# A change to a kernel

A Trainium2 kernel in raw Bass. Each change is traced through the code before it is run; then its result is given, and at the end why.

## The inputs

From the reference program:

~~~python
D_MODEL = 2048
BATCH = 1
SEQ = 256
DEPTH = 1
MIX_WIDTH = D_MODEL
HEAD_DIM = 128
ATTN_WIDTH = MIX_WIDTH // 2
ATTN_HEADS = ATTN_WIDTH // HEAD_DIM
POOL_WIDTH = MIX_WIDTH - ATTN_WIDTH
POOL_WINDOWS = (2, 4, 8, 16)
POOL_GROUPS = len(POOL_WINDOWS)
POOL_GROUP_WIDTH = POOL_WIDTH // POOL_GROUPS
IN_WIDTH = 3 * ATTN_WIDTH + POOL_WIDTH
MOBA_BLOCK = 256
MOBA_TOPK = 3
Q_CHUNK = 64
REL_BUCKETS = 32
REL_MAX_DIST = 1024
D_FF = 256 * ((8 * D_MODEL // 3 + 255) // 256)
CONV_WIDTH = 3
EPS = 1e-6
NEG = -1e30
DEPTH_2 = 2
N_META = 16
GRID_W = 64
EPS_2 = 1e-5
N_EVEN = (DEPTH_2 + 1) // 2
N_ODD = DEPTH_2 // 2
SSD_HEAD_DIM = 64
SSD_WIDTH = D_MODEL
SSD_HEADS = SSD_WIDTH // SSD_HEAD_DIM
SSD_GROUPS = 8
SSD_STATE = 128
SSD_GN = SSD_GROUPS * SSD_STATE
SSD_CONV = 5
SSD_CONV_CH = SSD_WIDTH + 2 * SSD_GN
CHUNK = 128
CONV_WIDTH_2 = D_MODEL
CONV_KERNEL = 31
IN_E = sum(IN_E_SIZES)
OUT_E = SSD_WIDTH + CONV_WIDTH_2
NA_HEAD_DIM = 64
NA_WIDTH = D_MODEL
NA_KH = 8
NA_KW = 16
def setup_inputs(seed=0):
    out = dict(first_inputs(seed))
    for name, value in second_inputs(seed + 1).items():
        if name != "x":
            out[name + "_2"] = value
    return out
def setup_inputs(seed=0):
    import zlib
    import numpy as np
    out = dict(_drawn_inputs(seed))
    spreads = {}
    factors = {'attn_norm_g': 3.832,
     'q_norm_g': 8.0,
     'k_norm_g': 8.0,
     'ffn_norm_g': 3.633,
     'conv_b': 7.642,
     'e_norm_g_2': 3.909,
     'e_conv_b_2': 3.938,
     'e_ssd_norm_g_2': 6.029,
     'e_dw_b_2': 8.0,
     'e_ln_g_2': 8.0,
     'e_ln_b_2': 8.0,
     'o_norm_g_2': 8.0,
     'o_rpb_2': 8.0,
     'final_norm_g_2': 22.183,
     'e_D_2': 64.0}
    for name, (base, spread) in spreads.items():
        noise = np.random.default_rng([zlib.crc32(name.encode()), seed]).standard_normal(out[name].shape)
        drawn = base * np.exp(spread * noise) if base else spread * noise
        out[name] = __import__('jax').numpy.asarray(drawn.astype(out[name].dtype))
    for name, factor in factors.items():
        out[name] = (out[name] * factor).astype(out[name].dtype)
    return out
~~~

## The kernel

This version passes the check below. Parts that the changes do not touch are left out, as marked.

~~~python
from contextlib import ExitStack
import concourse.bass as bass
import numpy as np
from concourse import mybir
P = 128
D = 2048
KT = D // P
META = 16
SEQ = 256
TOK = META + SEQ
HEADS = 8
FF = 5632
# ... lines 13 to 18 stand in the diff
NPAIR = 16
TAPS = 31
BK = (P, P, TOK - 2 * P)
NK, NR, NC, NS = 176, 88, 40, 44
# ... lines 23 to 30 left out
ADD, SUB, MUL, MAX = ALU.add, ALU.subtract, ALU.mult, ALU.max
PHASES = {
    "pin": (4, 4, 2), "qkv": (4, 12, 6), "mix": (8, 4, 2), "up": (44, 4, 2), "down": (8, 12, 2),
    "dt": (1, 4, 1), "xbc": (1, 8, 4), "ssd": (3, 24, 12), "ssd6": (1, 12, 6), "ssd7": (1, 4, 2), "glu": (8, 12, 6), "outa": (4, 8, 4),
    "outb": (8, 4, 2), "na": (16, 8, 4), "naout": (8, 4, 2),
}
def first(phase, what):
    n = 0
    for name, shape in PHASES.items():
        if name == phase:
            return n
        n += shape[0] * shape[what]
    raise KeyError(phase)
# ... lines 44 to 58 left out
class Slot:
    def __init__(self, phase, i, j, k, pair, add):
        self.phase, self.i, self.j, self.k, self.pair, self.add = phase, i, j, k, pair, add
    def at(self, per, extra):
        n = per * self.add + extra
        return self.pair * (2 * per) + n if not isinstance(self.pair, int) else 2 * per * self.pair + n
# ... lines 65 to 69 left out
def program(nc, io):
    ctx = ExitStack()
    with ctx:
        base = 16512
        arena = [base]
        def at(name, cols, dtype=F32, offset=None):
            size = 2 if dtype == BF16 else 4
            shape, n = [P, cols], cols * size
            if offset is None:
                offset = arena[0]
# ... lines 80 to 87 stand in the diff
        LINES = 3 * 16
        th, tl = xhl[:, LINES:LINES + KT * SEQ], xhl[:, LINES + KT * SEQ:LINES + 2 * KT * SEQ]
        Y = arena[0]
        Y2 = Y + FT * SEQ * 4
        arena[0] = Y2 + FT * SEQ * 4 + 256
        vec = at("vec", NVEC)
# ... lines 94 to 120 stand in the diff
        qk = at("qk", 512, F32, b + 12288)
        qkn = at("qkn", 512, F32, b + 14336)
# ... lines 123 to 127 left out
        xsq = [at(f"xsq{n}", 8 * TOK, F32, (Y, Y2)[n]) for n in range(2)]
        sc = at("sc", 384, F32, U)
        pts = at("pts", 384, F32, U + 1536)
        sm = at("sm", 8, F32, U + 3072)
        yah = at("yah", KT * TOK, F32R, Y)
        yal = at("yal", KT * TOK, F32R, Y + 17408)
        zb = at("zb", KT * TOK, F32, Y + 34816)
        uc = at("uc", KT * TOK, F32, Y + 52224)
        ybh = at("ybh", KT * TOK, F32R, Y + 52224)
        ybl = at("ybl", KT * TOK, F32R, Y + 34816)
        w = Y + 69632
        s0 = Y + 34816
# ... lines 140 to 151 left out
        pad5 = [at(f"pad5{n}", TOK + 4, F32, (s0 + 51712, s0 + 52832, s0 + 54016, U + 2624)[n]) for n in range(4)]
        ea = at("ea", 8, F32, s0 + 53952)
        acs = at("acs", TOK, F32, U)
        dtr = at("dtr", 3 * 64, F32, U + 1088)
        acsr = at("acsr", 3 * 64, F32, U + 1088 + 768)
        za = [nv, nt]
# ... lines 158 to 162 left out
        lsum = at("lsum", TOK, F32, w + 6656)
        lacc = at("lacc", TOK, F32, w + 8832)
# ... lines 165 to 172 stand in the diff
        qt = at("qt", SEQ, F32, n0 + 6144)
        kt_ = at("kt", 4 * 72, F32, n0 + 7168)
# ... lines 175 to 183 left out
        result = at("result", KT * SEQ, F32, n0 + 20480)
# ... lines 185 to 196 left out
        def sem(name):
            if name not in sems:
                sems[name] = ctx.enter_context(nc.semaphore(name))
            return sems[name]
        for s_ in range(RING):
            sem(f"raw_in{s_}")
        def chunk(phase, i, j):
            return i * PHASES[phase][1] + (first(phase, 1) + j)
        def turn(phase, i, j):
            return i * (PHASES[phase][1] // RING) + (first(phase, 1) + j) // RING
        def tile(phase, i, k):
            return i * PHASES[phase][2] + (first(phase, 2) + k)
        def pbank(phase, k):
            return bank[(first(phase, 2) + k) % 2]
        def wait_chunk_done(eng, phase, i, j):
# ... lines 212 to 217 stand in the diff
                self.begin()
            def begin(self, i=0, per=0, start=0):
# ... lines 220 to 231 left out
            def end(self, n=1):
                assert self.per in (0, self.k), f"{self.k} steps, not {self.per}"
                self.base += n * self.k
                self.begin()
        def tok(t, k, i, per, off, n, wide=TOK):
            if isinstance(i, int):
                o = (per * i + k) * wide + off
                return t[:, o:o + n]
            return t[:, bass.ds(i * (per * wide) + (k * wide + off), n)]
# ... lines 241 to 254 left out
        def _(sp):
            def load(phase, i, j, weights, tiles, k, off, width):
                s = j % RING
                sp.wait_ge(sem("lo_done"), chunk(phase, i, j) + 1)
# ... lines 259 to 261 left out
                sp.dma_start(raw[s][:, 0:width], src[:, off:off + width]).then_inc(sem(f"raw_in{s}"), 16)
            def stream(phase, weights, tiles, per_tile, width=CW, first_tile=0, between=()):
                n, chunks, _ = PHASES[phase]
                def body(i):
                    for j in range(chunks):
                        c = j % per_tile
                        wide = min(width, weights.shape[2] - c * width)
                        load(phase, i, j, weights, tiles, first_tile + j // per_tile, c * width, wide)
# ... lines 270 to 283 left out
            def x_load(q):
                part = slice(XPARTS[q] * TOK, XPARTS[q + 1] * TOK)
                sp.dma_start(x[:, part], io["x_tok"][:, part]).then_inc(sem(f"x_in{q}"), 16)
            sp.dma_start(raw[0][:, 0:2 * P], io["w_p"][0][:, 0:2 * P]).then_inc(sem("raw_first"), 16)
            x_load(1)
            sp.dma_start(raw[0][:, 2 * P:CW], io["w_p"][0][:, 2 * P:CW]).then_inc(sem("raw_in0"), 16)
# ... lines 290 to 294 left out
            sp.dma_start(onehot[0:33, :], io["c_onehot"][0:33, :]).then_inc(sem("onehot_in"), 16)
            for n in range(4, 10):
                pin_load(n)
            sp.dma_start(ident[:, :], io["c_ident"]).then_inc(sem("consts_in"), 16)
            sp.dma_start(corr[:, :], io["c_corr"]).then_inc(sem("consts_in"), 16)
            for n in range(10, 16):
                pin_load(n)
            for n in range(4):
                for j in range(12):
                    load("qkv", n, j, io["w_qkv"], 6, j // 2, (j % 2) * CW, CW)
                if n == 0:
                    sp.dma_start(vec[:, NFIRST:NVEC], io["vecs"][:, NFIRST:NVEC]).then_inc(sem("vec_in2"), 16)
                if n == 1:
                    for m in range(2):
# ... lines 309 to 315 stand in the diff
            with sp.Fori(2, 8) as i:
                for j in range(4):
                    load("mix", i, j, io["w_mix"], 2, j // 2, (j % 2) * CW, CW)
            def rpb_row(n):
                src = bass.AP(tensor=io["rpb"].tensor, offset=(4 + n) * P,
                              ap=[[15 * P, 2 * NPAIR], [0, 64], [1, P]])
                sp.dma_start(nrows[:, n].rearrange("h (q n) -> h q n", q=64),
                             src).then_inc(sem("nrows_out"), 16)
            rpb_row(0)
            stream("up", io["w_up"], 2, 2, between=((11, 1), (22, 2), (33, 3)))
            rpb_row(4)
            stream("down", io["w_down"], 2, 6)
            stream("dt", io["w_dt"], 1, 4, 512)
            stream("xbc", io["w_ssm"], 0, 2)
            stream("ssd", io["w_ssm"], 12, 2, first_tile=4)
            stream("ssd6", io["w_ssm"], 0, 2, first_tile=40)
            stream("ssd7", io["w_ssm"], 0, 2, first_tile=46)
            rpb_row(5)
# ... lines 334 to 339 stand in the diff
                for j in range(4):
                    load("na", i, j, io["w_na"], 4, j // 2, (j % 2) * CW, CW)
                sp.wait_ge(sem("chunk_done"), chunk("na", 0, 0) + RING)
                sp.wait_ge(sem("btr_free"), i * 2 + 2)
                for h in range(2):
                    for r in range(4):
                        rows = nrows[bass.ds(i * 2 + h, 1), 3 - r:7 - r, 55:55 + 32 * (P - 1)]
                        rows = rows.rearrange("a r (c n) -> c (a r) n", n=P - 1)[:, :, 0:48]
                        sp.dma_start(btr[32 * r:32 * r + 32, 192 * h:192 * h + 192].rearrange(
                            "c (r n) -> c r n", r=4), rows).then_inc(sem("btr_in"), 16)
                for j in range(4, 8):
                    load("na", i, j, io["w_na"], 4, j // 2, (j % 2) * CW, CW)
            for n, (tile_, half) in enumerate(((0, 0), (1, 0), (2, 0), (0, 1), (1, 1), (2, 1), (3, 0), (3, 1))):
                load("naout", n // 4, n % 4, io["w_naout"], 0, tile_, half * CW, CW)
            with sp.Fori(2, 8) as i:
                for j in range(4):
                    load("naout", i, j, io["w_naout"], 2, j // 2, (j % 2) * CW, CW)
            for n, (lo_, hi_) in enumerate(STORES):
                sp.wait_ge(sem("result_ready"), n + 1)
                o = slice(lo_ * SEQ, hi_ * SEQ)
                sp.dma_start(io["out"][:, o], result[:, o]).then_inc(sem("stored"), 16)
            sp.wait_ge(sem("stored"), 16 * len(STORES))
        @block.gpsimd
        def _(pool):
# ... lines 364 to 409 left out
            pool.wait_ge(sem("bank_free"), tile("pin", 3, 1) + 3)
# ... lines 411 to 462 left out
                        decay_rows(g + 1, 2 * k + 1)
# ... lines 464 to 471 stand in the diff
                    split("glu", i, j)
            with pool.Fori(0, 4) as i:
                for j in range(8):
                    split("outa", i, j)
# ... lines 476 to 482 stand in the diff
            for h in range(2):
                for b_ in range(2):
                    ins = G.memset(by_row(btm, (2 * h + b_) * NK, (0, NC)[b_], 4), 0.0)
            ins.then_inc(sem("meta_ready"), 1)
            pool.wait_ge(sem("meta_ready"), 1)
            with pool.Fori(0, NPAIR) as i:
                pool.wait_ge(sem("btr_in"), i * 128 + 128)
                pool.wait_ge(sem("btm_free"), i + 1)
                for h in range(2):
                    raw_ = btr[:, 192 * h:192 * h + 192].rearrange("p (r n) -> p r n", r=4)
                    for b_ in range(2):
                        m_ = cmask[:, 4 * NC * b_:4 * NC * (b_ + 1)].rearrange("p (r n) -> p r n", r=4)
                        from_ = raw_[:, :, (8, 0)[b_]:(8, 0)[b_] + NC]
                        ins = G.tensor_tensor(by_row(btm, (2 * h + b_) * NK, (4, 0)[b_], NC), from_, m_, ADD)
                    ins.then_inc(sem("btr_free"), 1)
        @block.scalar
        def _(act):
# ... lines 500 to 503 left out
            act.dma_start(vec[:, 0:NFIRST], io["vecs"][:, 0:NFIRST]).then_inc(sem("vec_in"), 16)
            act.dma_start(x[:, 0:XPARTS[1] * TOK], io["x_tok"][:, 0:XPARTS[1] * TOK]).then_inc(sem("x_in0"), 16)
            EXP_LN, SILU, EXP_TANH, SIGMOID = 6, 18, 0, 2
            table(EXP_LN)
            A = nc.scalar
            ch = Chain(act, "act_steps")
            def split(phase, i, j, lead=LEAD):
# ... lines 511 to 517 stand in the diff
                A.activation(tok(result, k, i, 2, 0, SEQ, SEQ), tok(x, k, i, 2, META, SEQ), ACT.Identity,
                             scale=vcol("g_final", k, i, 2)).then_inc(sem("gained"), 1)
            def square(src, k, n):
                act.wait_ge(sem("acc_done"), n + 1)
                A.activation(sq[:, k * TOK:k * TOK + TOK], src, ACT.Square).then_inc(sem("sq_done"), 1)
            def norm(n, from_=0):
# ... lines 524 to 526 left out
                A.activation(nt[:, from_:TOK], bank[2][:, from_:TOK], ACT.Ln, scale=1.0 / D,
                             bias=eps[:, e:e + 1]).then_inc(sem("ln_done"), 1)
                act.wait_ge(sem("ln_done"), n + 1)
                A.activation(nt[:, from_:TOK], nt[:, from_:TOK], ACT.Exp, scale=-0.5).then_inc(sem("r0_ready"), 1)
            def gate(out, src, func, ready, scale=1.0):
                A.activation(out, src, func, scale=scale).then_inc(sem(ready), 1)
            def residual(phase, ph):
                def body(i, last=False, begun=False):
                    for j in range(PHASES[phase][1]):
                        if not (last and j >= PHASES[phase][1] - LEAD) and not (begun and j == 0):
                            split(phase, i, j)
                        half = PHASES[phase][1] // 2
                        if j % half == half - 1:
                            k = j // half
                            evacuated(phase, i, k)
                            square(tok(x, k, i, 2, 0, TOK), k, i * 2 + (16 * ph + k))
                            if phase == "naout":
                                gained(i, k)
                if phase == "naout":
                    with act.Fori(2, 7) as i:
                        body(i)
                    body(7, last=True)
                elif phase == "down":
                    body(0, begun=True)
                    with act.Fori(1, 7) as i:
                        body(i)
                    table(EXP_LN)
                    body(7)
                else:
                    with act.Fori(2 if phase == "mix" else 0, 8) as i:
                        body(i)
# ... lines 558 to 564 stand in the diff
                    A.activation(th[:, n * SEQ:n * SEQ + SEQ], x[:, n * TOK + META:n * TOK + TOK], ACT.Identity,
                                 scale=vcol("g_attn", n)).then_inc(sem("xh_ready"), 1)
            def squares(q):
                m = 4 * (q % 2) * TOK
# ... lines 569 to 579 stand in the diff
                first_hi(j)
            scaled_hi(3)
# ... lines 582 to 593 left out
            def probs(h):
                act.wait_ge(sem("sc_ready"), h)
                A.activation(sc[:, 0:P], sc[:, 0:P], ACT.Exp, bias=sm[:, 0:1],
                             accum_out=sm[:, 2:3])
                A.activation(sc[:, P:384], sc[:, P:384], ACT.Exp, bias=sm[:, 1:2],
                             accum_out=sm[:, 3:4]).then_inc(sem("exp_done"), 1)
            def probs_out(h):
                act.wait_ge(sem("pt_done"), h)
                A.copy(pts[:, :], bank[5][:, 0:384]).then_inc(sem("pts_ready"), 1)
            def rsqrt(h):
                act.wait_ge(sem("vq_ready"), h)
                ch.link(A.activation(nq[:, :], vq[:, :], ACT.Ln))
                A.activation(nq[:, :], nq[:, :], ACT.Exp, scale=-0.5).then_inc(sem("r0q"), 1)
# ... lines 607 to 614 left out
            def qkv(i, before=True, pooled=False):
                for j in range(12):
# ... lines 617 to 621 left out
                    if jj == 4:
                        evacuated("qkv", i, 3 * m + 1)
                        A.activation(sqq[:, :], qk[:, :], ACT.Square).then_inc(sem("sqq_ready"), 1)
# ... lines 625 to 693 left out
            A.activation(dtb[0:64, :], dta[0:64, :], ACT.Exp, scale=-1.0).then_inc(sem("dt_exp"), 1)
# ... lines 695 to 861 left out
            def nprobs_out(i, h):
                act.wait_ge(sem("npt_done"), i * 2 + (h - 1))
                A.copy(nps[h][0:NR, :], bank[3 + 2 * h][0:NR, :]).then_inc(sem("nps_ready"), 1)
            def nvalues_in(i):
                act.wait_ge(sem("nvt_done"), i)
                A.copy(nvr[0:NR, :], bank[2][0:NR, :]).then_inc(sem("nvr_ready"), 1)
# ... lines 868 to 884 left out
            with act.Fori(1, NPAIR) as i:
                na(i, True)
            split("naout", 0, 0)
            nvalues_in(NPAIR)
            split("naout", 0, 1)
# ... lines 890 to 892 left out
            split("naout", 0, 2)
            nprobs_out(NPAIR, 0)
            nprobs_out(NPAIR, 1)
            split("naout", 0, 3)
            for n in range(4):
                split("naout", 1, n)
                evacuated("naout", n // 2, n % 2)
                square(tok(x, n % 2, n // 2, 2, 0, TOK), n % 2, 16 * 5 + n)
                gained(n // 2, n % 2)
            residual("naout", 5)
            norm(6, META)
        @block.tensor
# ... lines 905 to 914 stand in the diff
                wait_lo(pe, phase, i, j)
                s, pb_ = j % RING, to if to else pbank(phase, k)
# ... lines 917 to 925 stand in the diff
                if done:
                    ins.then_inc(sem("chunk_done"), 1)
            def ktiles(j, per=2, total=16, size=8):
                return range(j % per * size, min(total, (j % per + 1) * size))
            def stream_x(phase, i, j, off=0, n=TOK):
                product(phase, i, j, j // 2, xh, xl, ktiles(j), TOK, off, n, j % 2 == 0, j % 2 == 1)
            def stream_t(phase, i, j):
                product(phase, i, j, j // 2, th, tl, ktiles(j), SEQ, 0, SEQ, j % 2 == 0, j % 2 == 1)
            def norm(n, cols=TOK):
                T.matmul(bank[2][:, 0:cols], ones[:, :], acc[:, 0:cols], start=True,
                         stop=True).then_inc(sem("ss_done"), 1)
            def restart():
                for n in range(2):
                    T.transpose(bank[5][:, n * P:n * P + P], ident[:, :], ident[:, :])
            def pin_product(j, n, kts, done=True):
                product("pin", j // 4, j % 4, n % 2, th, tl, kts, SEQ, 0, SEQ, kts[0] == 0, kts[-1] == 15,
                        pin_bank[n], done)
            pe.wait_ge(sem("lo_first"), 1)
# ... lines 944 to 950 stand in the diff
                    T.matmul(bank[0][:, 0:SEQ], wl, th[:, o:o + SEQ], start=False, stop=False)
                else:
                    pin_product(0, 0, (kt,), kt == 7)
            for n in range(1, 4):
                pin_product(n, n, range(8))
            for kt in range(8, 16):
                pe.wait_ge(sem("xs_ready"), kt + 1)
                pin_product(4, 0, (kt,), kt == 15)
# ... lines 959 to 967 left out
            for n in range(4, 8):
                if n >= 6:
                    pe.wait_ge(sem("bank_free"), n - 3)
                for j in (2 * n, 2 * n + 1):
                    pin_product(j, n, ktiles(j))
# ... lines 973 to 990 left out
            def turn_values(h, i, k):
                pe.wait_ge(sem("bank_free"), tile("qkv", i, k) + 3)
# ... lines 993 to 1033 left out
            pe.wait_ge(sem("bank_free"), tile("mix", 0, 0) + 1)
            mixing(0, 0, range(8, 16), start=True)
            turn_values(8, 3, 5)
            pe.wait_ge(sem("bank_free"), tile("mix", 0, 1) + 1)
# ... lines 1038 to 1052 left out
            for j in range(4):
                if j % 2 == 0:
                    pe.wait_ge(sem("bank_free"), tile("mix", 2, j // 2) - 1)
                product("mix", 2, j, j // 2, fh, fl, ktiles(j), SEQ, 0, SEQ, j % 2 == 0, j % 2 == 1)
            with pe.Fori(3, 8) as i:
                for j in range(4):
                    if j % 2 == 0:
                        pe.wait_ge(sem("bank_free"), tile("mix", i, j // 2) + 1)
# ... lines 1061 to 1078 left out
            def down(i, again=False):
                for j in range(12):
                    kts = ktiles(j, 6, FT)
                    pe.wait_ge(sem("f_ready"), kts[-1] + 1)
# ... lines 1083 to 1189 left out
            def outa(i, begin=False, spread=False):
                for j in range(8):
                    k = j // 2
                    if j % 2 == 0:
                        if not begin:
                            pe.wait_ge(sem("bank_free"), tile("outa", i, k) - 1)
                        elif k < 2:
                            pe.wait_ge(sem("bank_free"), tile("outa", i, k) + 1)
                    product("outa", i, j, k, yah, yal, ktiles(j), TOK, 0, TOK, j % 2 == 0, j % 2 == 1,
                            four[k])
# ... lines 1200 to 1216 left out
            def nscores(i):
                pe.wait_ge(sem("bank_free"), tile("na", i, 0) + 2)
# ... lines 1219 to 1265 left out
            na(0, False)
            na(1, True, False)
# ... lines 1268 to 1274 stand in the diff
            projecting(0, 0, range(8), start=True)
            nvalues(NPAIR, 1)
            nscores(NPAIR)
            nvturn()
            pe.wait_ge(sem("bank_free"), tile("naout", 0, 1) + 1)
# ... lines 1280 to 1291 left out
            projecting(6, 3, range(8), start=True)
            projecting(7, 3, range(8, 16), stop=True)
# ... lines 1294 to 1302 stand in the diff
                        pe.wait_ge(sem("bank_free"), tile("naout", i, j // 2) + 1)
# ... lines 1304 to 1315 stand in the diff
            T.matmul(bank[2][:, META:TOK], ones[:, :], sq[:, TOK + META:2 * TOK], start=False,
                     stop=True).then_inc(sem("ss_done"), 1)
        @block.vector
        def _(dve):
            V = nc.vector
            ch = Chain(dve, "vector_steps")
            dve.sem_inc(sem("lo_done"), RING)
            dve.sem_inc(sem("bank_free"), 2)
            dve.sem_inc(sem("acc_done"), 2)
            dve.sem_inc(sem("ln_acc"), 2)
            dve.sem_inc(sem("btm_free"), 1)
# ... lines 1327 to 1334 stand in the diff
            def scaled(phase, i, j, k, out, r, n=TOK, roff=0):
                wait_chunk_done(dve, phase, i, j)
                freed(phase, i, k, V.tensor_tensor(out, pbank(phase, k)[:, 0:n],
                                                   r[:, roff:roff + n], MUL))
            def both(src, hi_, lo_, gain):
                ch.link(V.tensor_scalar(hi_, src, gain, None, MUL))
                return V.scalar_tensor_tensor(out=lo_, in0=src, scalar=gain, in1=hi_.bitcast(F32),
                                              op0=MUL, op1=SUB)
            def both_of(src, hi_, lo_):
                ch.link(V.tensor_scalar(hi_, src, 1.0, None, MUL))
                return V.tensor_tensor(lo_, src, hi_.bitcast(F32), SUB)
            def add_square(k, n):
                dve.wait_ge(sem("sq_done"), n + 1)
                dve.wait_ge(sem("acc_done"), n + 2)
                V.tensor_tensor(acc[:, :], acc[:, :], sq[:, k * TOK:k * TOK + TOK],
# ... lines 1350 to 1354 left out
            def norm_begin(n, e, from_=0):
                dve.wait_ge(sem("ln_done"), n + 1)
                V.tensor_scalar(nv[:, from_:TOK], bank[2][:, from_:TOK], 1.0 / D, e, MUL,
                                ADD).then_inc(sem("nv_ready"), 1)
            def norm_end(n, out, from_=0):
                dve.wait_ge(sem("nv_ready"), n + 1)
                dve.wait_ge(sem("r0_ready"), n + 1)
                newton(out[:, from_:TOK], nv[:, from_:TOK], nt[:, from_:TOK], acc[:, from_:TOK])
# ... lines 1363 to 1365 left out
            V.memset(eps[:, 0:1], EPS1)
            V.memset(eps[:, 1:2], EPS2)
# ... lines 1368 to 1374 stand in the diff
                for n in range(XPARTS[q], XPARTS[q + 1]):
                    o = slice(n * SEQ, n * SEQ + SEQ)
                    dve.wait_ge(sem("xh_ready"), n + 1)
                    V.scalar_tensor_tensor(out=tl[:, o], in0=x[:, n * TOK + META:n * TOK + TOK],
                                           scalar=vcol("g_attn", n), in1=th[:, o].bitcast(F32), op0=MUL,
                                           op1=SUB).then_inc(sem("xs_ready"), 1)
            def pin(n):
                wait_chunk_done(dve, "pin", *((1, n) if n < 4 else (n // 2, n % 2 * 2 + 1)))
# ... lines 1383 to 1394 stand in the diff
            for j in range(1, 4):
                first_lo(j)
# ... lines 1397 to 1409 left out
            V.tensor_tensor(acc[:, :], a_[:, 0:TOK], a_[:, TOK:2 * TOK], ADD).then_inc(sem("acc_done"), 16)
# ... lines 1411 to 1414 left out
            norm_end(0, rs[0])
# ... lines 1416 to 1531 left out
            def residual(phase, ph, off, n, gain=None):
# ... lines 1533 to 1548 left out
                def body(i, last=False, begun=False):
                    half = PHASES[phase][1] // 2
                    for j in range(PHASES[phase][1]):
                        if phase != "outb" and not (last and j >= PHASES[phase][1] - LEAD) and not (begun and j == 0):
                            split(phase, i, j)
                        if last and phase == "naout" and j == 3:
                            landed(i, j, 1, pbank(phase, 1), i)
                        elif j % half == half - 1:
                            finish(i, j, j // half, pbank(phase, j // half), i)
                if phase == "naout":
# ... lines 1559 to 1569 left out
                    with dve.Fori(2, 7) as i:
                        body(i)
                    body(7, last=True)
                elif phase == "mix":
# ... lines 1574 to 1578 left out
                    with dve.Fori(2, 8) as i:
                        ch.begin(i, 2, 2)
                        body(i)
                    ch.end(6)
# ... lines 1583 to 1599 stand in the diff
            split("up", 0, 0)
            norm(1, rs[1], EPS1)
# ... lines 1602 to 1610 left out
            def up(i, last=False):
                split("up", i, 1)
                scaled("up", i, 1, 0, ug[:, 2:SEQ + 2], rs[1], SEQ, META)
                split("up", i, 2)
                taps(ug, cg, 0, i).then_inc(sem("cg_ready"), 1)
                split("up", i, 3)
                scaled("up", i, 3, 1, uv[:, 2:SEQ + 2], rs[1], SEQ, META)
# ... lines 1618 to 1621 left out
                ch.link(taps(uv, cv, 1, i))
# ... lines 1623 to 1669 left out
            def dt_sums():
                ch.link(V.tensor_tensor_scan(acs[H, :], dta[H, :], dta[H, :], 0.0, ADD, ALU.bypass))
                V.tensor_tensor(acs[32:64, :], dta[32:64, :], acs[32:64, :],
                                SUB).then_inc(sem("acs_ready"), 1)
# ... lines 1674 to 1889 left out
            def difference(n):
                V.tensor_tensor(unit(n), unit(n), mean, SUB).then_inc(sem("ln_diff"), 1)
# ... lines 1892 to 1896 left out
            def added(n):
                i, k = divmod(n, 4)
                wait_chunk_done(dve, "outa", i, 2 * k + 1)
                out, xt = four[k][:, 0:TOK], x[:, n * TOK:n * TOK + TOK]
                ch.link(V.tensor_tensor(out, out, ars[:, :], MUL))
                V.tensor_tensor(xt, xt, out, ADD).then_inc(sem("bank_free"), 1)
# ... lines 1903 to 1940 left out
            dve.wait_ge(sem("lo_done"), chunk("na", 0, 0) + (LEAD + RING))
# ... lines 1942 to 1969 left out
                return ap.rearrange("p (b r c) -> p r b c", r=4, b=2)
            def pair_out(i, back=0):
# ... lines 1972 to 1978 stand in the diff
                ch.link(V.scalar_tensor_tensor(out=nzs[:, :], in0=nez[:, :], scalar=1.0, in1=nz[:, :],
                                               op0=ADD, op1=MUL))
            r1 = rs[1]
            def view(ap, dims):
                return bass.AP(tensor=ap.tensor, offset=ap.offset, ap=[ap.ap[0]] + dims)
            def keyed(i, j, k, to, r_):
                wait_chunk_done(dve, "na", i, j)
                from_ = pbank("na", k)
                if to is nvt:
                    meta, rows, dims = [[216, 2], [NS, 4], [1, 4]], [[172, 2], [NS, 4], [1, NC]], [[24, 2], [64, 4], [1, NC]]
# ... lines 1989 to 2044 left out
            dve.wait_ge(sem("gained"), KT)
# ... lines 2046 to 2063 left out
def _layout(i):
# ... lines 2065 to 2115 left out
    corr = np.concatenate([w / np.minimum(t + 1, w) for w in (2, 4, 8, 16)])
    rpb = np.zeros((2 * NPAIR, 15, P), f)
    rpb[:, :, 48:79] = i["o_rpb_2"][0]
    return {
# ... lines 2120 to 2127 left out
        "c_cmask": np.concatenate([np.tile(np.where(inside[32 * b:32 * b + 32, 24 * b:24 * b + NC], 0, NEG), (4, 4))
# ... lines 2129 to 2131 left out
def kernel(**inputs):
# ... lines 2133 to 2137 left out
    io = {k: nc.dram_tensor(k, a.shape, mybir.dt.from_np(a.dtype), kind="ExternalInput").ap()
          for k, a in arrays.items()}
    io["out"] = nc.dram_tensor("out", (P, KT * SEQ), F32, kind="ExternalOutput").ap()
# ... lines 2141 to 2144 left out
~~~

## The check

Each version is built for the chip and then run in the instruction-level simulator with its race detector on. The run must end, and the outputs must be finite and agree with the reference within bounds. A version can fail by a data race, a semaphore race, a deadlock, NaN or inf, wrong values, a read of memory that it has not written, or a refusal by the build. The simulator fills memory that was never written with NaN and refuses most reads of bytes that still belong to an earlier tile.

## Change 1, to the kernel above

~~~diff
--- before.py
+++ after.py
@@ -13,6 +13,9 @@
 FT = FF // P
 RING = 4
 CW = 8 * P
+LINE = 16
+GROUP = 2 * P + LINE
+WSLOT = 4 * GROUP
 LEAD = 3
 EPS1, EPS2 = 1e-6, 1e-5
 NEG = -1e30
@@ -80,8 +83,11 @@
                 arena[0] += -(-n // 32) * 32
             return nc.alloc_sbuf_tensor_at(name, shape, dtype, offset=offset)
         raw = [at(f"raw{s}", CW) for s in range(RING)]
-        whi = [at(f"whi{s}", CW, F32R) for s in range(RING)]
-        wlo = [at(f"wlo{s}", CW, F32R) for s in range(RING)]
+        rs = [at(f"rs{n}", TOK) for n in range(2)]
+        acc = at("acc", TOK)
+        whi = [at(f"whi{s}", WSLOT, F32R) for s in range(RING)]
+        wlo = [at(f"wlo{s}", WSLOT, F32R) for s in range(RING)]
+        nv = at("nv", TOK)
         x = at("x", KT * TOK)
         xhl = at("xhl", 2 * KT * TOK, F32R)
         xh, xl = xhl[:, 0:KT * TOK], xhl[:, KT * TOK:2 * KT * TOK]
@@ -94,27 +100,24 @@
         ident = at("ident", P)
         ones = at("ones", P)
         tri = at("tri", 2 * DW, BF16)
-        cmask = at("cmask", 4 * 2 * NC)
-        rs = [at(f"rs{n}", TOK) for n in range(2)]
+        S0 = arena[0]
         sq = at("sq", 2 * TOK)
-        acc = at("acc", TOK)
-        nv = at("nv", TOK)
         nt = at("nt", TOK)
-        corr = at("corr", 64)
         eps = at("eps", 2)
         U = arena[0]
         fhl = at("fhl", LINES + 2 * FT * SEQ, F32R, Y)
         fh, fl = fhl[:, LINES:LINES + FT * SEQ], fhl[:, LINES + FT * SEQ:LINES + 2 * FT * SEQ]
         ug = at("ug", SEQ + 2, F32, U)
         uv = at("uv", SEQ + 2, F32, U + 1056)
-        cg = at("cg", SEQ, F32, U + 2112)
-        cv = at("cv", SEQ, F32, U + 3136)
+        cg = at("cg", SEQ, F32, S0)
+        cv = at("cv", SEQ, F32, S0 + TOK * 4)
         a = Y + 16 * SEQ * 4 + LINES * 4
         b = Y2 + 16 * SEQ * 4 + LINES * 4
         praw = at("praw", 8 * TOK, F32, a)
         pa = at("pa", 8 * TOK, F32, a + 8704)
         pb = at("pb", 6 * TOK, F32, a + 2 * 8704)
         poolw = [at("poolw0", 4 * SEQ, F32, a + 23936), at("poolw1", 4 * SEQ, F32, b + 24576)]
+        corr = at("corr", 64, F32, a + 28032)
         btab = at("btab", HEADS * 384, F32, b)
         onehot = at("onehot", 384, F32, a + 8704)
         browt = at("browt", 384, F32, a + 2 * 8704)
@@ -165,8 +168,9 @@
         ars = at("ars", TOK, F32, w + 11008)
         lt = [at(f"lt{n}", TOK, F32, w + 12096 + n * 1088) for n in range(2)]
         lsq = at("lsq", 2 * TOK, F32, w + 15360)
-        ohl = at("ohl", LINES + 2 * KT * SEQ, F32R, Y)
-        oh, ol = ohl[:, LINES:LINES + KT * SEQ], ohl[:, LINES + KT * SEQ:LINES + 2 * KT * SEQ]
+        ohl = at("ohl", 2 * KT * TOK, F32R, Y)
+        oh, ol = ohl[:, 0:KT * TOK], ohl[:, KT * TOK:2 * KT * TOK]
+        cmask = at("cmask", 4 * 2 * NC, F32, w + 17536)
         n0 = Y + 34816
         btr = at("btr", 2 * 192, F32, n0)
         btm = at("btm", 4 * NK, F32, n0 + 3072)
@@ -212,6 +216,20 @@
             eng.wait_ge(sem("chunk_done"), chunk(phase, i, j) + (1 + RING))
         def wait_lo(eng, phase, i, j):
             eng.wait_ge(sem("lo_done"), chunk(phase, i, j) + (1 + RING))
+        def spread(phase, i, j):
+            if isinstance(i, int):
+                return chunk(phase, i, j) >= chunk("dt", 0, 0)
+            return first(phase, 1) >= first("dt", 1)
+        def tiles_of(t, spread_):
+            if spread_:
+                t = t[:, :].rearrange("p (q m) -> p q m", m=GROUP)[:, :, 0:2 * P]
+                return t.rearrange("p q (h n) -> p h q n", n=P)
+            return t[:, LINE:LINE + CW].rearrange("p (h q n) -> p h q n", h=2, n=P)
+        def raw_tiles(t):
+            return t[:, :].rearrange("p (h q n) -> p h q n", h=2, n=P)
+        def wtile(t, r, spread_):
+            o = r % 4 * GROUP + r // 4 * P if spread_ else LINE + r * P
+            return t[:, o:o + P]
         class Chain:
             def __init__(self, eng, name):
                 self.eng, self.sem, self.base = eng, sem(name), 0
@@ -309,7 +327,6 @@
                         sp.dma_start(poolw[m][:, :], io["w_pool"][m]).then_inc(sem("poolw_in"), 16)
                 if n == 2:
                     sp.dma_start(tri[:, :].bitcast(F32), io["c_tri"]).then_inc(sem("mask_in"), 16)
-                    sp.dma_start(cmask[:, :], io["c_cmask"]).then_inc(sem("mask_in"), 16)
             for n, half in enumerate((1, 0)):
                 for j in range(4):
                     load("mix", n, j, io["w_mix"], 0, j, half * CW, CW)
@@ -334,6 +351,8 @@
             stream("glu", io["w_glu"], 6, 2)
             rpb_row(6)
             stream("outa", io["w_outa"], 4, 2)
+            sp.wait_ge(sem("bank_free"), tile("outa", 0, 0))
+            sp.dma_start(cmask[:, :], io["c_cmask"]).then_inc(sem("cmask_in"), 16)
             stream("outb", io["w_outb"], 2, 2)
             sp.wait_ge(sem("nrows_out"), 16 * 7)
             with sp.Fori(0, NPAIR) as i:
@@ -464,8 +483,9 @@
             def split(phase, i, j, lead=LEAD):
                 s = (j + lead) % RING
                 pool.wait_ge(sem("hi_done"), chunk(phase, i, j) + (lead + 1))
-                nc.gpsimd.tensor_tensor(wlo[s][:, :], raw[s][:, :], whi[s][:, :].bitcast(F32),
-                                        SUB).then_inc(sem("lo_done"), 1)
+                wide = spread(phase, i, j + lead)
+                nc.gpsimd.tensor_tensor(tiles_of(wlo[s], wide), raw_tiles(raw[s]),
+                                        tiles_of(whi[s], wide).bitcast(F32), SUB).then_inc(sem("lo_done"), 1)
             pool.wait_ge(sem("lo_done"), chunk("glu", 0, 0) + (LEAD + RING))
             with pool.Fori(0, 8) as i:
                 for j in range(12):
@@ -476,7 +496,7 @@
             with pool.Fori(0, 8) as i:
                 for j in range(4):
                     split("outb", i, j)
-            pool.wait_ge(sem("mask_in"), 32)
+            pool.wait_ge(sem("cmask_in"), 16)
             pool.wait_ge(sem("btr_in"), 128)
             def by_row(t_, o, from_, n):
                 return t_[:, o:o + NK].rearrange("p (r n) -> p r n", r=4)[:, :, from_:from_ + n]
@@ -511,7 +531,10 @@
                 s = (j + lead) % RING
                 act.wait_ge(sem(f"raw_in{s}"), turn(phase, i, j + lead) * 16 + 16)
                 act.wait_ge(sem("chunk_done"), chunk(phase, i, j) + (lead + 1))
-                A.copy(whi[s][:, :], raw[s][:, :]).then_inc(sem("hi_done"), 1)
+                if spread(phase, i, j + lead):
+                    A.copy(tiles_of(whi[s], True), raw_tiles(raw[s])).then_inc(sem("hi_done"), 1)
+                else:
+                    A.copy(whi[s][:, LINE:LINE + CW], raw[s][:, :]).then_inc(sem("hi_done"), 1)
             def evacuated(phase, i, k):
                 act.wait_ge(sem("bank_free"), tile(phase, i, k) + 3)
             def gained(i, k):
@@ -558,7 +581,7 @@
                 ch.end()
             def first_hi(j):
                 act.wait_ge(sem(f"raw_in{j}"), 16)
-                A.copy(whi[j][:, :], raw[j][:, :]).then_inc(sem("hi_done"), 1)
+                A.copy(whi[j][:, LINE:LINE + CW], raw[j][:, :]).then_inc(sem("hi_done"), 1)
             def scaled_hi(q):
                 act.wait_ge(sem(f"x_in{q}"), 16)
                 for n in range(XPARTS[q], XPARTS[q + 1]):
@@ -569,11 +592,11 @@
                 A.activation(xsq[q // 2][:, m:m + 4 * TOK], x[:, 4 * q * TOK:4 * (q + 1) * TOK],
                              ACT.Square).then_inc(sem("sq_done"), 4)
             act.wait_ge(sem("raw_first"), 16)
-            A.copy(whi[0][:, 0:2 * P], raw[0][:, 0:2 * P]).then_inc(sem("hi_first"), 1)
+            A.copy(whi[0][:, LINE:LINE + 2 * P], raw[0][:, 0:2 * P]).then_inc(sem("hi_first"), 1)
             act.wait_ge(sem("vec_in"), 16)
             scaled_hi(0)
             act.wait_ge(sem("raw_in0"), 16)
-            A.copy(whi[0][:, 2 * P:CW], raw[0][:, 2 * P:CW]).then_inc(sem("hi_done"), 1)
+            A.copy(whi[0][:, LINE + 2 * P:LINE + CW], raw[0][:, 2 * P:CW]).then_inc(sem("hi_done"), 1)
             scaled_hi(1)
             scaled_hi(2)
             for j in range(1, 4):
@@ -905,10 +928,11 @@
         def _(pe):
             T = nc.tensor
             pe.sem_inc(sem("chunk_done"), RING)
-            def by_lines(ap):
-                if ap.shape[-1] != TOK:
+            def by_lines(ap, wide):
+                if not wide:
                     return ap
-                return bass.AP(tensor=ap.tensor, offset=ap.offset, ap=[ap.ap[0], [4, 4], [16, TOK // 16], [1, 4]])
+                return bass.AP(tensor=ap.tensor, offset=ap.offset,
+                               ap=[ap.ap[0], [4, 4], [LINE, ap.shape[-1] // LINE], [1, 4]])
             def product(phase, i, j, k, mh, ml, kts, width, off, n, start, stop, to=None, done=True):
                 if start and phase not in ("pin", "mix", "outa", "naout"):
                     pe.wait_ge(sem("bank_free"), tile(phase, i, k) + 1)
@@ -917,9 +941,10 @@
                 out = pb_[:, 0:n]
                 for n_, kt in enumerate(kts):
                     r, o = kt % (4 if phase == "dt" else 8), kt * width + off
-                    wh, wl = whi[s][:, r * P:r * P + P], wlo[s][:, r * P:r * P + P]
+                    wide = spread(phase, i, j)
+                    wh, wl = wtile(whi[s], r, wide), wtile(wlo[s], r, wide)
                     head, last = start and n_ == 0, stop and n_ == len(kts) - 1
-                    to_, xh_, xl_ = (by_lines(a) for a in (out, mh[:, o:o + n], ml[:, o:o + n]))
+                    to_, xh_, xl_ = (by_lines(a, wide) for a in (out, mh[:, o:o + n], ml[:, o:o + n]))
                     T.matmul(to_, wh, xh_, start=head, stop=False)
                     T.matmul(to_, wh, xl_, start=False, stop=False)
                     ins = T.matmul(to_, wl, xh_, start=False, stop=last)
@@ -944,7 +969,7 @@
             for kt in range(8):
                 pe.wait_ge(sem("xs_ready"), kt + 1)
                 if kt < 2:
-                    wh, wl = whi[0][:, kt * P:kt * P + P], wlo[0][:, kt * P:kt * P + P]
+                    wh, wl = wtile(whi[0], kt, False), wtile(wlo[0], kt, False)
                     o = kt * SEQ
                     T.matmul(bank[0][:, 0:SEQ], wh, th[:, o:o + SEQ], start=kt == 0, stop=False)
                     T.matmul(bank[0][:, 0:SEQ], wh, tl[:, o:o + SEQ], start=False, stop=False)
@@ -1268,7 +1293,7 @@
             with pe.Fori(2, NPAIR) as i:
                 na(i, True)
             def projecting(n, n_tile, kts, start=False, stop=False, done=True):
-                product("naout", n // 4, n % 4, n_tile % 2, oh, ol, kts, SEQ, 0, SEQ, start, stop,
+                product("naout", n // 4, n % 4, n_tile % 2, oh, ol, kts, TOK, 0, SEQ, start, stop,
                         {2: bank[2], 3: bank[3]}.get(n_tile), done)
             pe.wait_ge(sem("o_ready"), 8)
             pe.wait_ge(sem("bank_free"), tile("naout", 0, 0) + 1)
@@ -1294,9 +1319,7 @@
             for j in range(4):
                 if j % 2 == 0:
                     pe.wait_ge(sem("bank_free"), tile("naout", 2, j // 2) - 1)
-                product("naout", 2, j, j // 2, oh, ol, ktiles(j), SEQ, 0, SEQ, j % 2 == 0, j % 2 == 1)
-                if j == 0:
-                    restart()
+                product("naout", 2, j, j // 2, oh, ol, ktiles(j), TOK, 0, SEQ, j % 2 == 0, j % 2 == 1)
             def last_products(i, last=False):
                 for j in range(4):
                     if j % 2 == 0:
@@ -1304,12 +1327,9 @@
                     if last and j == 3:
                         pe.wait_ge(sem("acc_done"), 2 + 95)
                         T.matmul(bank[2][:, META:TOK], ones[:, :], acc[:, META:TOK], start=True, stop=False)
-                    product("naout", i, j, j // 2, oh, ol, ktiles(j), SEQ, 0, SEQ, j % 2 == 0,
+                    product("naout", i, j, j // 2, oh, ol, ktiles(j), TOK, 0, SEQ, j % 2 == 0,
                             j % 2 == 1)
-            with pe.Fori(3, 5) as i:
-                last_products(i)
-            restart()
-            with pe.Fori(5, 7) as i:
+            with pe.Fori(3, 7) as i:
                 last_products(i)
             last_products(7, last=True)
             pe.wait_ge(sem("sq_done"), 96)
@@ -1327,8 +1347,12 @@
             def split(phase, i, j, lead=LEAD):
                 s = (j + lead) % RING
                 dve.wait_ge(sem("hi_done"), chunk(phase, i, j) + (lead + 1))
-                V.tensor_tensor(wlo[s][:, :], raw[s][:, :], whi[s][:, :].bitcast(F32),
-                                SUB).then_inc(sem("lo_done"), 1)
+                if spread(phase, i, j + lead):
+                    V.tensor_tensor(tiles_of(wlo[s], True), raw_tiles(raw[s]), tiles_of(whi[s], True).bitcast(F32),
+                                    SUB).then_inc(sem("lo_done"), 1)
+                else:
+                    V.tensor_tensor(wlo[s][:, LINE:LINE + CW], raw[s][:, :], whi[s][:, LINE:LINE + CW].bitcast(F32),
+                                    SUB).then_inc(sem("lo_done"), 1)
             def freed(phase, i, k, ins):
                 ins.then_inc(sem("bank_free"), 1)
                 dve.wait_ge(sem("bank_free"), tile(phase, i, k) + 3)
@@ -1368,7 +1392,7 @@
             V.memset(ones[:, :], 1.0).then_inc(sem("ones_ready"), 1)
             def first_lo(j):
                 dve.wait_ge(sem("hi_done"), j + 1)
-                V.tensor_tensor(wlo[j][:, :], raw[j][:, :], whi[j][:, :].bitcast(F32),
+                V.tensor_tensor(wlo[j][:, LINE:LINE + CW], raw[j][:, :], whi[j][:, LINE:LINE + CW].bitcast(F32),
                                 SUB).then_inc(sem("lo_done"), 1)
             def scaled_lo(q):
                 dve.wait_ge(sem(f"x_in{q}"), 16)
@@ -1383,12 +1407,12 @@
                 freed("pin", n // 2, n % 2, V.tensor_tensor(
                     praw[:, n * TOK + META:n * TOK + TOK], pin_bank[n][:, 0:SEQ], rs[0][:, META:TOK], MUL))
             dve.wait_ge(sem("hi_first"), 1)
-            V.tensor_tensor(wlo[0][:, 0:2 * P], raw[0][:, 0:2 * P], whi[0][:, 0:2 * P].bitcast(F32),
+            V.tensor_tensor(wlo[0][:, LINE:LINE + 2 * P], raw[0][:, 0:2 * P], whi[0][:, LINE:LINE + 2 * P].bitcast(F32),
                             SUB).then_inc(sem("lo_first"), 1)
             dve.wait_ge(sem("vec_in"), 16)
             scaled_lo(0)
             dve.wait_ge(sem("hi_done"), 1)
-            V.tensor_tensor(wlo[0][:, 2 * P:CW], raw[0][:, 2 * P:CW], whi[0][:, 2 * P:CW].bitcast(F32),
+            V.tensor_tensor(wlo[0][:, LINE + 2 * P:LINE + CW], raw[0][:, 2 * P:CW], whi[0][:, LINE + 2 * P:LINE + CW].bitcast(F32),
                             SUB).then_inc(sem("lo_done"), 1)
             scaled_lo(1)
             scaled_lo(2)
@@ -1583,17 +1607,19 @@
                 elif phase == "down":
                     body(0, begun=True)
                     ch.end()
-                    with dve.Fori(1, 8) as i:
+                    with dve.Fori(1, 7) as i:
                         ch.begin(i, 2, 1)
                         body(i)
-                    ch.end(7)
+                    ch.end(6)
+                    body(7)
+                    ch.end()
                 else:
                     with dve.Fori(0, 8) as i:
                         ch.begin(i, 2)
                         body(i)
                     ch.end(8)
             dve.wait_ge(sem("vec_in2"), 16)
-            dve.wait_ge(sem("mask_in"), 32)
+            dve.wait_ge(sem("mask_in"), 16)
             residual("mix", 1, META, SEQ, "g_ffn")
             ch.mark(V.memset(ug[:, 0:2], 0.0))
             ch.link(V.memset(uv[:, 0:2], 0.0))
@@ -1972,7 +1998,7 @@
                 dve.wait_ge(sem("npv_done"), i - back)
                 ch.link(V.tensor_tensor(by_rows(no[:, :]), by_blocks(bank[7][:, 0:SEQ]), by_rows(nzs[:, :]), MUL))
                 n = back + 1
-                o = slice((i - n) * SEQ, (i - n + 1) * SEQ) if isinstance(i, int) else bass.ds(i * SEQ - n * SEQ, SEQ)
+                o = slice((i - n) * TOK, (i - n) * TOK + SEQ) if isinstance(i, int) else bass.ds(i * TOK - n * TOK, SEQ)
                 both_of(no[:, :], oh[:, o], ol[:, o]).then_inc(sem("o_ready"), 1)
             def pair_gate(i):
                 dve.wait_ge(sem("nez_ready"), i)
~~~

### Trace

1. Inventory, in diff order.
 - Constants: `LINE` = 16, `GROUP` = 272, `WSLOT` = 1088.
 - `whi`/`wlo` grow from 1024 to 1088 columns; `rs`, `acc`, `nv` move ahead of `x`.
 - `cmask` and `corr` leave the arena; `cg`/`cv` go to `S0`, over `sq`.
 - `corr` goes to `a + 28032`, `cmask` to `w + 17536`; `ohl` loses its lead-in and takes stride `TOK`.
 - New helpers: `spread`, `tiles_of`, `raw_tiles`, `wtile`.
 - SP: the `cmask` load moves after `stream("outa")`, on `cmask_in`.
 - Pool, scalar and vector splits, `first_hi`, `first_lo` use the new layouts; Pool waits on `cmask_in`.
 - PE: `by_lines` takes `wide`; `product` uses `wtile`; naout uses width `TOK`; the `restart()` calls in naout go, and the loops merge into `Fori(3, 7)`.
 - Vector: `down` unrolls its last trip; `mask_in` waits for 16; `pair_out` strides by `TOK`.

2. Do writer and reader of a weight slot agree on addresses? Spread: `tiles_of` gives h step 128, q step 272, n step 1, and `raw_tiles` takes tile 4h + q. `wtile` reads `r % 4 * GROUP + r // 4 * P`. For r = 0: 0; r = 5: 272 + 128 = 400, which is h = 1, q = 1; r = 7: 816 + 128 = 944, ending at 1072, inside 1088. Plain: 16 + 7·128 = 912, ending at 1040. For `dt`, r = kt % 4 is h = 0, q = 0..3, the first 512 raw columns that its load fills. They agree.

3. Do the engines choose the same layout for one chunk? PE judges by its own chunk, the splitters by j + 3. The one boundary is down to dt. With i = 7, j = 8 the target is first + 84 + 11 = first + 95, plain; j = 9 gives first + 96, which is `chunk("dt", 0, 0)`, spread. That needs an integer i. The scalar engine already has `Fori(1, 7)` then `body(7)`; the vector engine now has the same. Trip i = 6, j = 11 targets first + 86, plain, as the symbolic branch returns. Loops in later phases return true, including Pool's glu, outa and outb; `up` running into `down` returns false. The boundary is handled on all three sides.

4. Does unrolling upset the vector engine's step counter? `ch.begin(i, 2, 1)` over six trips, `ch.end(6)` adds 12, then `body(7)` counts 2 from `per` 0 and `ch.end()` adds 2. The total 14 equals the old 7·2, and the assertion admits per = 0 or k. Closed.

5. Are the new operands legal? The split operands have three free dims, [2, 4, 128]. The Trainium skill's DVE page on scalar operands describes the tensor-tensor layout as three 3-D patterns, and its SBUF page counts partitions apart as the channel count. `pair_out` already hands `tensor_tensor` operands of p r b c. Starts are 4-byte aligned and all operands are SBUF, so Pool may use them.

6. `by_lines` with n = 256 gives [4,4],[16,16],[1,4], covering 0..255 once; 272 gives 17 groups. Output and moving operand are permuted alike, so sums land in the same columns. Products with another n in left-out lines cannot be checked. Does `outa(..., spread=False)` shadow the helper? Only in `outa`'s own body; `product` resolves the outer function.

7. `ohl`: 2·16·272·4 = 34816 bytes, ending exactly at `n0`. Writer: `(i - n) * TOK` for 256 columns; reader: `kt * TOK`, n = 256. The 16-column gaps are never read. The longer tail lies over `yal`, read by outa; PE runs outa before na, and `pair_out` waits `npv_done`, so those reads are done.

8. `cg` covers S0..+1024, `cv` S0+1088..+2112, inside the 2176 bytes of `sq`. Could a square of `down` overwrite a live `cv`? The square waits `evacuated("down", 0, 0)`; PE's tile 0 waits `f_ready` for `kts[-1] + 1`, reaching 44, so the f values built from `cg`/`cv` are finished. At the front, the vector engine consumed mix's squares in `add_square`, and `norm(1, ...)` comes before `up`'s taps. No overlap in time.

9. `corr`: `poolw0` is 4096 bytes, ending at a + 28032; `corr` ends at a + 28288 = Y + 44864, below Y2 = Y + 45056. `pb` ends at a + 23936. Mix's `fh` tiles 0..15 end at `a`; tile 43 covers `corr` only late in `up`. `xsq` covers Y..+8704 and Y2 on. Clear.

10. `cmask`: Y + 87168 to Y + 88448; `lsq` ends at w + 17536, its start. `pad5[0]` (s0 + 51712) and `pad5[1]` (s0 + 52832) share bytes, as does `fhl`. Is the DMA ordered after them? SP first issues every outa load, each behind `lo_done`, then waits `bank_free` at `tile("outa", 0, 0)`. With the initial 2, that means every tile up to the third-last of glu freed, so the xbc and ssd consumers are past. That count is reached without SP's later loads, hence no cycle. Pool waits `cmask_in` 16, one DMA, before reading. Names in lines 140–183 that might share these bytes are left out.

11. `mask_in` now gets only tri's 16, and the vector engine waits 16. No printed line still waits for 32.

12. Space: 16512 + raw 16384 + rs 2176 + acc 1088 + weights 34816 + nv 1088 + x 17408 + xhl 34816 + Y regions 90368 + ident and ones 1024 + sq 2176 + nt 1088 + eps 32 = 218976. U now needs 3728 (`pad5[3]`) where `cv` needed 4160. That is 222704 of 229376, leaving 6672 for `vec` and `tri`, whose widths are left out. Growth is 2048 − 1280 − 256 − 432 = 80 bytes, so a refusal needs the former margin below 80.

13. Removing `restart()` drops only transposes into bank 5; no wait or increment goes with them. `Fori(3, 7)` keeps trips 3 to 6, and the `bank_free` waits sit inside `last_products`.

14. Weighing: no printed line gives a fault. The riskiest new access is the down-to-dt layout switch, closed by `body(7)` on both splitters; next is the late `cmask` DMA, closed by the `lo_done` and `bank_free` waits. The residue is the space margin and left-out sharers of `cmask`'s bytes. The forecast is a pass.

Verdict before the run: it passes the check (chance of passing: 81 in 100).

### Result

The version passed the check. It also gave the right result on a Trainium2 chip.

## Why change 1 passed

A near version read memory that it had not written, or went out of bounds:

~~~text
RuntimeError: Attempt to read data for sbuf tensor wlo0_60 (id: 17) accessed memory that's partially uninitialized
~~~

From that version to this one:

~~~diff
--- before.py
+++ after.py
@@ -1608,8 +1608,10 @@
                     body(0, begun=True)
                     ch.end()
-                    with dve.Fori(1, 8) as i:
+                    with dve.Fori(1, 7) as i:
                         ch.begin(i, 2, 1)
                         body(i)
-                    ch.end(7)
+                    ch.end(6)
+                    body(7)
+                    ch.end()
                 else:
                     with dve.Fori(0, 8) as i:
~~~

The riskiest place is the switch of weight layout between `down` and `dt`. `spread` can judge by chunk only when `i` is an integer; for a loop variable it returns `first(phase, 1) >= first("dt", 1)`, false for `down`. The splitters run three chunks ahead: in trip 7, j = 9 gives 84 + 12 = 96 past the first `down` chunk, which is `chunk("dt", 0, 0)`. PE reads that chunk spread. The line that keeps it right is the vector engine's unrolled `body(7)`, matching the scalar engine's.

The near version differs only there: `dve.Fori(1, 8)` kept trip 7 symbolic, so `split` wrote `wlo[s][:, LINE:LINE + CW]`, columns 16 to 1039. Chunk j + 3 = 12 uses slot 12 % 4 = 0, hence `wlo0`. PE's `wtile` for r = 0 reads columns 0 to 127. Every earlier split of that slot was plain too, so columns 0 to 15 had never been written: "partially uninitialized". The message names the tensor but not the reader; PE's matmul with `wl` is the likely one.

The rule comes from the code: writer and reader of a slot must get the same answer from `spread` for the same chunk. The read refusal is the simulator's, as the message shows. The near version on a chip: not run; PE would take wrong low parts there.

The trace in hindsight. Step 3 decided it: it found the one layout boundary, computed j = 9 as first + 96, and saw that an integer `i` was needed on the vector engine, as `body(7)` now supplies. It did not add that a plain write leaves columns 0 to 15 of the slot unwritten, which is how the near version showed the mismatch. Step 12's margin rested on the unprinted widths of `vec` and `tri`; the build settles it. Step 10's left-out names over the bytes of `cmask`, and step 6's left-out products, are settled for this check by the pass; the correct chip result agrees.

To carry over. When a change gives a ring buffer two layouts chosen by a build-time test, check that every lookahead writer resolves the test for the target chunk as its reader does, especially in the last trip of a symbolic loop before the switch.
